# A change to a kernel

A Trainium2 kernel in raw Bass. Each change is traced through the code before it is run; then its result is given, and at the end why.

## The inputs

From the reference program:

~~~python
D_MODEL = 1024
BATCH = 1
SEQ = 256
DEPTH = 1
GRID_W = 64
CTX_LEN = 256
N_MIXERS = 2
N_HEADS = 16
HEAD_DIM = D_MODEL // N_HEADS
NA_MAX_ROWS = 8
NA_COLS = 16
POOL_SIZES = (2, 4, 8, 16)
N_POOL_GROUPS = len(POOL_SIZES)
POOL_GROUP_DIM = D_MODEL // N_POOL_GROUPS
N_EXPERTS = 32
TOP_K = 4
D_EXPERT = D_MODEL
SWIGLU_LIMIT = 7.0
SWIGLU_ALPHA = 1.702
RMS_EPS = 1e-6
N_ATTN_LAYERS = (DEPTH + N_MIXERS - 1) // N_MIXERS
N_POOL_LAYERS = DEPTH // N_MIXERS
kernel_name = 'hybrid_natten_pool_moe_dit'
_drawn_inputs = setup_inputs
def setup_inputs(seed: int = 0) -> dict:
    key = jax.random.key(seed)
    ks = jax.random.split(key, 20)
    f32 = jnp.float32
    D = D_MODEL
    nrm = lambda k, shape, s: jax.random.normal(k, shape, f32) * s
    return {
        'x': nrm(ks[0], (BATCH, SEQ, D), 1.0),
        'c': nrm(ks[1], (BATCH, D), 1.0),
        'ctx': nrm(ks[2], (BATCH, CTX_LEN, D), 1.0),
        'c_ctx': nrm(ks[3], (D,), 1.0),
        'ada_w': nrm(ks[4], (DEPTH, D, 6 * D), 0.5 * D ** -0.5),
        'ada_b': nrm(ks[5], (DEPTH, 6 * D), 0.02),
        'norm_g': 1.0 + nrm(ks[6], (DEPTH, 4, D), 0.05),
        'na_w_qkv': nrm(ks[7], (N_ATTN_LAYERS, D, 3 * D), D ** -0.5),
        'na_w_o': nrm(ks[8], (N_ATTN_LAYERS, D, D), D ** -0.5),
        'na_rpb': nrm(ks[9], (N_ATTN_LAYERS, N_HEADS, 2 * NA_MAX_ROWS - 1, 2 * NA_COLS - 1), 0.1),
        'pool_w': nrm(ks[10], (N_POOL_LAYERS, N_POOL_GROUPS, POOL_GROUP_DIM, POOL_GROUP_DIM), POOL_GROUP_DIM ** -0.5),
        'pool_b': nrm(ks[11], (N_POOL_LAYERS, N_POOL_GROUPS, POOL_GROUP_DIM), 0.02),
        'pool_scale': 1.0 + nrm(ks[12], (N_POOL_LAYERS, D), 0.1),
        'moe_w_router': nrm(ks[13], (DEPTH, D, N_EXPERTS), D ** -0.5),
        'moe_b_router': nrm(ks[14], (DEPTH, N_EXPERTS), 0.01),
        'moe_w_up': nrm(ks[15], (DEPTH, N_EXPERTS, D, 2 * D_EXPERT), D ** -0.5),
        'moe_b_up': nrm(ks[16], (DEPTH, N_EXPERTS, 2 * D_EXPERT), 0.02),
        'moe_w_down': nrm(ks[17], (DEPTH, N_EXPERTS, D_EXPERT, D), D_EXPERT ** -0.5),
        'moe_b_down': nrm(ks[18], (DEPTH, N_EXPERTS, D), 0.02),
    }
def setup_inputs(seed=0):
    import zlib
    import numpy as np
    out = dict(_drawn_inputs(seed))
    spreads = {}
    factors = {'na_rpb': 4.332, 'moe_b_up': 8.0, 'moe_b_down': 8.0, 'moe_b_router': 2.778}
    for name, (base, spread) in spreads.items():
        noise = np.random.default_rng([zlib.crc32(name.encode()), seed]).standard_normal(out[name].shape)
        drawn = base * np.exp(spread * noise) if base else spread * noise
        out[name] = __import__('jax').numpy.asarray(drawn.astype(out[name].dtype))
    for name, factor in factors.items():
        out[name] = (out[name] * factor).astype(out[name].dtype)
    return out
~~~

## The kernel

This version passes the check below. Parts that the changes do not touch are left out, as marked.

~~~python
from contextlib import ExitStack
import concourse.bass as bass
import numpy as np
from concourse import mybir
from concourse.alu_op_type import AluOpType as ALU
F32 = mybir.dt.float32
F32R = mybir.dt.float32r
BF16 = mybir.dt.bfloat16
I32 = mybir.dt.int32
ACT = mybir.ActivationFunctionType
AX = mybir.AxisListType
P = 128
D = 1024
TOK = 256
CTX = 256
KC = D // P
# ... lines 17 to 19 left out
E, TOPK = 32, 4
SLOTS = 64
MAX_EXTRA = (TOK * TOPK) // SLOTS - 1
# ... lines 23 to 28 stand in the diff
ADA0, QK, VV, ADA1, ADA2, WO, EXP = 0, 8, 16, 20, 28, 36, 40
PER, UPS = 6, 4
BIAS_SLOTS, BIAS_ROWS = 10, 6
def build(nc, x, c, ctx_in, c_ctx, ada_w, ada_b, norm_g, w_qkv, w_o, rpb, w_router, b_router,
          w_up, b_up, w_down, b_down, out):
    with ExitStack() as st:
        def sb(name, shape, dt=F32):
            return st.enter_context(nc.sbuf_tensor(name, shape, dt))
# ... lines 37 to 39 left out
        def sem(name):
            return st.enter_context(nc.semaphore(name))
        pair = [st.enter_context(nc.psum_tensor(f"pair{i}", [P, 2, HALF], F32)) for i in range(4)]
        bank = [pair[i // 2][:, i % 2, :] for i in range(8)]
# ... lines 44 to 50 left out
        hT_mem = sb("hT_mem", [P, KC * 512])
        hT = hT_mem[:, :].rearrange("p (k t) -> p k t", k=KC)
        oT = hT_mem[:, 0:2048].rearrange("p (k t) -> p k t", k=KC)
        acc = hT_mem[:, 2048:4096].rearrange("p (t d) -> p t d", t=2)
# ... lines 55 to 61 stand in the diff
        v_round = also("v_round", [P, 4 * D])
        v_mem = sb("v_mem", [P, 4 * D])
        v = v_mem[:, :].rearrange("p (t d) -> p t d", t=4)
        xT = v_mem[:, 0:512].rearrange("p (j s) -> p j s", j=4)
        glu = v_mem[:, 512:1024]
        lin = v_mem[:, 1024:1536]
        sig = v_mem[:, 1536:2048]
        act = v_mem[:, 2048:2560]
        aT = v_mem[:, 2560:3072].rearrange("p (j s) -> p j s", j=4)
# ... lines 71 to 76 stand in the diff
        for i in range(4):
            mod_high.append(also(f"mod_high{i}", [P, D]))
            mod.append(sb(f"mod{i}", [P, D]))
        gate1, shift2, scale2, gate2 = mod
        h_high = [m[:, :].rearrange("p (k t) -> p k t", k=2) for m in mod_high]
        probs_mem = mod[2], mod[3]
        probs = [m[:, 512 * i:512 * i + 512] for m in probs_mem for i in range(2)]
# ... lines 84 to 95 stand in the diff
        gT = pT_mem[0:E, 768:768 + TOK]
        comb = pT_mem[:, 512:768].rearrange("p (t a s) -> p t a s", t=2, a=2)
        w_high = [pT_high[:, :], gain_high[:, :]]
        ident = sb("ident", [P, P])
        ones = sb("ones", [P, P])
        before = sb("before", [P, P])
        sel = sb("sel", [P, 2, P])
        pmod = sb("pmod", [P, 1])
        slot_no = sb("slot_no", [P, 2, SLOTS])
        qcol = sb("qcol", [P, 1])
# ... lines 106 to 112 stand in the diff
        ssq3 = sb("ssq3", [P, 2])
        ssq4 = sb("ssq4", [P, 2])
        ms = sb("ms", [P, 8, 2])
        rstd = sb("rstd", [P, 8, 2])
        nmax = sb("nmax", [P, 2, 2])
        psum_p = sb("psum_p", [P, 2, 2])
        rinv = sb("rinv", [P, 2, 2])
        wr = sb("wr", [P, KC, E])
        br = sb("br", [P, E])
        bup = tokens[0:E, 0:2, :].rearrange("p a d -> p (a d)")
        xe = hT_mem[:, 0:HALF]
        bup_parts = tokens[:, 2, :].bitcast(BF16)[0:3 * E, :]
        bup_part = hT_mem[0:E, 2048:3072].bitcast(BF16)
        bdown = tokens[0:E, 3, :]
        rank_e, gate_e2 = small[:, 0:2, :], small[:, 4:6, :]
        rT, blocks, first = mod[1][0:E, 0:TOK], mod[1][0:E, 256:260], mod[1][0:E, 260:261]
        owner, base, place, inside = (mod[1][0:E, a:a + NCOL] for a in (320, 384, 448, 512))
        owner3 = mod[1][0:3 * E, 576:576 + NCOL]
        bsel = mod[1][0:3 * E, 640:640 + SLOTS // 2].bitcast(BF16)
        rank_col = sb("rank_col", [P, 2, NCOL])
        gate_col = sb("gate_col", [P, 2, NCOL])
        block_no = sb("block_no", [E, NCOL])
        whose_i = sb("whose_i", [1, NCOL], I32)
        ends_i = sb("ends_i", [1, E], I32)
# ... lines 137 to 141 left out
        in_g0, gcol_ready, cols_ready = sem("in_g0"), sem("gcol_ready"), sem("cols_ready")
        rowsT_done, mod_dve, mod_act = sem("rowsT_done"), sem("mod_dve"), sem("mod_act")
        in_c, in_adab, in_x, in_ctx = sem("in_c"), sem("in_adab"), sem("in_x"), sem("in_ctx")
        in_router, in_gain, in_res = sem("in_router"), sem("in_gain"), sem("in_res")
# ... lines 146 to 152 left out
        rows_ready, bc_done = sem("rows_ready"), sem("bc_done")
# ... lines 154 to 157 left out
        bias_ready, bias_used = sem("bias_ready"), sem("bias_used")
        s_done, max_ready, exp_ready = sem("s_done"), sem("max_ready"), sem("exp_ready")
# ... lines 160 to 166 stand in the diff
        gT_done, gT_ready = sem("gT_done"), sem("gT_ready")
        counts_done, blocks_ready, first_done = sem("counts_done"), sem("blocks_ready"), sem("first_done")
        owner_ready, rT_done, rT_ready, tables_done = sem("owner_ready"), sem("rT_done"), sem("rT_ready"), sem("tables_done")
        tables_ready, rank_ready, bsel_ready, bup_split = sem("tables_ready"), sem("rank_ready"), sem("bsel_ready"), sem("bup_split")
# ... lines 171 to 218 left out
        BC1 = [(0, 0), (0, 1), (0, 2), (0, 3)]
# ... lines 220 to 287 left out
        def _(pool):
            g = nc.gpsimd
            n = 0
# ... lines 291 to 297 stand in the diff
                pool.wait_ge(consts, 2 + j)
                g.iota(pmod[32 * j:32 * j + 32, :], [[0, 1]], base=0, channel_multiplier=1,
                       allow_small_or_imprecise_dtypes=True).then_inc(consts, 1)
            pool.wait_ge(consts, 6)
            g.iota(block_no[:, :], [[1, NCOL]], base=0, channel_multiplier=0,
                   allow_small_or_imprecise_dtypes=True).then_inc(consts, 1)
            pool.wait_ge(consts, 7)
            g.affine_select(out=ident[:, :], in_=ident[:, :], compare_op=ALU.not_equal, fill=1.0, base=0,
                            pattern=[[-1, P]], channel_multiplier=1).then_inc(consts, 1)
            g.affine_select(out=before[:, :], in_=ones[:, :], compare_op=ALU.is_gt, fill=0.0, base=0,
                            pattern=[[1, P]], channel_multiplier=-1).then_inc(consts, 1)
# ... lines 309 to 314 left out
            pool.dma_start(wr[:, :, :], w_router[0].rearrange("(k p) e -> p k e", p=P)).then_inc(in_router, 16)
            pool.dma_start(br[:, :], b_router[0:1, :].to_broadcast([P, E])).then_inc(in_router, 16)
# ... lines 317 to 326 left out
            g.tensor_scalar(qcol[:, :], qcol[:, :], -float(WIN // 2), 0.0, ALU.add, ALU.max).then_inc(pool_step, 1)
            pool.wait_ge(pool_step, 6)
            g.tensor_scalar(qcol[:, :], qcol[:, :], float(GRID_W - WIN), 0.0, ALU.min, ALU.add).then_inc(pool_step, 1)
            pool.wait_ge(pool_step, 7)
            g.tensor_scalar(wmask[:, :], wmask[:, :], qcol[:, 0:1], None, ALU.subtract).then_inc(pool_step, 1)
            pool.wait_ge(pool_step, 8)
            g.tensor_scalar(wtmp[:, 0, :], wmask[:, :], 0.0, NEG, ALU.is_lt, ALU.mult).then_inc(pool_step, 1)
            g.tensor_scalar(wtmp[:, 1, :], wmask[:, :], float(WIN - 1), NEG, ALU.is_gt, ALU.mult).then_inc(pool_step, 1)
            pool.wait_ge(pool_step, 10)
            g.tensor_tensor(wmask[:, :], wtmp[:, 0, :], wtmp[:, 1, :], ALU.add).then_inc(pool_step, 1)
            pool.wait_ge(pool_step, 11)
            for j in range(4):
                pool.wait_ge(ctx_high, j + 1)
                g.tensor_tensor(hT_low[:, 2 * j:2 * j + 2, TOK:2 * TOK], hT[:, 2 * j:2 * j + 2, TOK:2 * TOK],
                                h_high[j][:, :, TOK:2 * TOK], ALU.subtract).then_inc(ctx_split, 1)
            def gain_row(i):
# ... lines 343 to 346 left out
                pool.dma_start(gain[:, :], norm_g[0][i:i + 1, :].to_broadcast([P, D])).then_inc(in_gain, 16)
            def mask_bias(h):
# ... lines 349 to 351 left out
                g.tensor_tensor(rows8, rows8, wmask[:, :].unsqueeze(1).to_broadcast([P, BIAS_ROWS, GRID_W]),
                                ALU.add).then_inc(bias_ready, 1)
# ... lines 354 to 356 left out
            for m in range(DUOS):
                pool.wait_ge(sum_inv, m + 1)
                for j in range(2):
                    pr = probs[2 * (m % 2) + j]
                    g.tensor_scalar(pr, pr, rinv[:, m % 2, j:j + 1], 1.0, ALU.mult, ALU.mult).then_inc(prob_ready, 1)
# ... lines 362 to 371 left out
        def _(sc):
# ... lines 373 to 379 stand in the diff
            sc.wait_ge(in_c, 32)
# ... lines 381 to 387 stand in the diff
                sc.wait_ge(in_x if t < 2 else in_ctx, 16)
                s.activation(kT_mem[:, D * t:D * t + D], tokens[:, t, :], ACT.Square,
                             accum_out=ssq[:, t:t + 1]).then_inc(ssq_ready, 1)
            for i in range(8):
                sc.wait_ge(tr_done, i + 1)
                t, k0 = i // 2, 4 * (i % 2)
                s.activation(hT[:, k0:k0 + 4, P * t:P * t + P], bank[TR_BANK[i]][:, :].rearrange("p (k t) -> p k t", k=4),
                             ACT.Copy).then_inc(tr_act, 1)
# ... lines 396 to 402 left out
            for i in range(0, 24, 2):
                proj_here(sc, i)
                if i < 8:
                    s.activation(by_row(qT[:, i, :]), backwards(bank[i % 8][:, 0:TOK]), ACT.Copy, scale=HD ** -0.5).then_inc(proj_act, 1)
                elif i < 16:
                    s.activation(kT[:, i - 8, :], bank[i % 8][:, :], ACT.Copy).then_inc(proj_act, 1)
                else:
                    s.activation(v[:, (i - 16) // 2, 0:HALF], bank[i % 8][:, :], ACT.Copy).then_inc(proj_act, 1)
            def take_shift2(i):
                sc.wait_ge(bc_done, 2 + i + 1)
                s.activation(shift2[:, HALF * i:HALF * i + HALF], bank[7][:, :], ACT.Copy).then_inc(bc_act, 1)
# ... lines 414 to 420 left out
            def take_probsT(m):
# ... lines 422 to 425 left out
                s.activation(probsT[:, a:a + 2, :, :].rearrange("p u k t -> p (u k t)"),
                             pair[2][:, :, :].rearrange("p u c -> p (u c)"), ACT.Copy).then_inc(pT_ready, 1)
# ... lines 428 to 433 left out
            take_probsT(DUOS - 1)
# ... lines 435 to 440 stand in the diff
            sc.dma_start(bup, b_up[0]).then_inc(in_bup, 16)
            sc.dma_start(bdown, b_down[0]).then_inc(in_bdown, 16)
            for t in range(2):
                if t == 1:
                    sc.wait_ge(ssq_ready, 7)
                for i in range(2):
                    if (t, i) != (1, 1):
                        sc.wait_ge(wo_done, 2 * t + i + 1)
                    else:
# ... lines 450 to 466 stand in the diff
                s.activation(xe, bank[3][:, :], ACT.Copy).then_inc(xe_ready, 1)
            def take_xT(b):
                sc.wait_ge(xeT_done, b + 1)
                s.activation(xT, bank[3][:, :].rearrange("p (j s) -> p j s", j=4), ACT.Copy).then_inc(xT_ready, 1)
            take_xe(0)
            sc.wait_ge(gT_done, 1)
            s.activation(gT, bank[7][0:E, 0:TOK], ACT.Copy).then_inc(gT_ready, 1)
            take_xT(0)
            sc.wait_ge(rT_done, 1)
            s.activation(rT, bank[7][0:E, 0:TOK], ACT.Copy).then_inc(rT_ready, 1)
            def block_step(b, is_first=False):
# ... lines 478 to 483 left out
                s.activation(gate_slot, bank[4][:, TOK:TOK + 1], ACT.Copy).then_inc(slot_gates, 1)
                s.activation(combT, bank[4][:, 0:TOK].rearrange("p (t s) -> p t s", t=2), ACT.Copy).then_inc(combT_ready, 1)
                sc.wait_ge(aT_high, b + 1)
                s.activation(aT[:, 2:4, :], bank[4][:, 0:TOK].rearrange("p (j s) -> p j s", j=2),
                             ACT.Copy).then_inc(aT_act, 1)
# ... lines 489 to 491 left out
                s.activation(y_high, bank[2][:, :], ACT.Copy, scale=gate_slot).then_inc(y_ready, 1)
# ... lines 493 to 502 left out
        def _(ve):
            d = nc.vector
            steps = [0]
            def step(ins):
                ins.then_inc(dve_step, 1)
                steps[0] += 1
                ve.wait_ge(dve_step, steps[0])
            d.memset(adab[:, :, :], 0.0).then_inc(adab_zero, 1)
            d.memset(condT[:, :, :], 0.0).then_inc(cond_ready, 1)
            ve.wait_ge(c_sig, 1)
            d.tensor_tensor(csig, csig, crow, ALU.mult).then_inc(c_silu, 1)
# ... lines 514 to 517 left out
            def mean_squares(k, src, cols):
                d.tensor_scalar(ms[:, k, 0:cols], src, 1.0 / D, EPS, ALU.mult, ALU.add).then_inc(ms_ready, 1)
            for part in range(2):
# ... lines 521 to 523 left out
                for t in range(2 * part, 2 * part + 2):
                    d.tensor_scalar(tokens[:, t, :], tokens[:, t, :], rstd[:, part, t % 2:t % 2 + 1], None,
                                    ALU.mult).then_inc(mod_ready, 1)
            def take_rows(g):
                ve.wait_ge(ring_free, (ADA0, ADA1, ADA2)[g] + KC)
                if g == 0:
                    ve.wait_ge(in_adab, 32)
# ... lines 531 to 542 stand in the diff
            ve.wait_ge(cols_ready, 4)
            ve.wait_ge(tr_act, 8)
            def modulate_even(part, chunks=range(0, KC, 2)):
                for k in chunks:
                    h = hT[:, k, TOK * part:TOK * part + TOK]
                    d.tensor_scalar(h, h, scol[:, k % 4, k // 4, part:part + 1], hcol[:, k % 4, k // 4, part:part + 1],
                                    ALU.mult, ALU.add).then_inc(mod_dve, 1)
            def split_x(j):
# ... lines 551 to 554 left out
                d.tensor_tensor(hT_low[:, 2 * j:2 * j + 2, 0:TOK], h, h_high[j][:, :, 0:TOK], ALU.subtract).then_inc(x_split, 1)
# ... lines 556 to 559 left out
            def split_weights(s):
# ... lines 561 to 569 left out
                d.tensor_tensor(ring_low[:, slot, cols], w, w_high[s % 2], ALU.subtract).then_inc(w_split, 1)
            def take_projections(what):
                for i in range(8 * what + 1, 8 * what + 8, 2):
                    proj_here(ve, i)
                    if what == 0:
                        d.tensor_scalar(by_row(qT[:, i, :]), backwards(bank[i % 8][:, 0:TOK]), HD ** -0.5, None, ALU.mult).then_inc(proj_dve, 1)
                    elif what == 1:
                        d.tensor_copy(kT[:, i - 8, :], bank[i % 8][:, :]).then_inc(proj_dve, 1)
                    else:
                        d.tensor_copy(v[:, (i - 16) // 2, HALF:D], bank[i % 8][:, :]).then_inc(proj_dve, 1)
# ... lines 580 to 600 left out
            def make_gate1(i):
# ... lines 602 to 604 left out
                d.tensor_tensor(gate1[:, h], bank[7][:, :], gain[:, h], ALU.mult).then_inc(bc_dve, 1)
            def scores(m):
# ... lines 607 to 611 left out
                d.tensor_tensor(sl, sl, bias[:, b0:b0 + 2, 2 * GRID_W * (1 - t):2 * GRID_W * (1 - t) + 256], ALU.add).then_inc(bias_used, 1)
# ... lines 613 to 615 left out
                d.tensor_reduce(nmax[:, m % 2, :], pair[m % 2][:, :, :], AX.X, ALU.max, negate=True).then_inc(max_ready, 1)
            def invert(m):
# ... lines 618 to 620 left out
                d.reciprocal(rinv[:, m % 2, :], psum_p[:, m % 2, :]).then_inc(sum_inv, 1)
# ... lines 622 to 634 left out
                if m == ADA2_AT + 2:
                    take_rows(2)
# ... lines 637 to 642 stand in the diff
                h = slice(HALF * i, HALF * i + HALF)
                d.scalar_tensor_tensor(scale2[:, h], bank[i][:, :], 1.0, gain[:, h], ALU.add, ALU.mult).then_inc(bc_dve, 1)
            ve.wait_ge(in_bup, 16)
            step(d.tensor_copy(bup_parts[0:E, :], bup))
            step(d.tensor_tensor(bup, bup, bup_parts[0:E, :], ALU.subtract))
            step(d.tensor_copy(bup_part, bup))
            step(d.tensor_tensor(bup, bup, bup_part, ALU.subtract))
            d.tensor_copy(bup_parts[E:2 * E, :], bup_part)
            d.tensor_copy(bup_parts[2 * E:3 * E, :], bup).then_inc(bup_split, 1)
            ve.wait_ge(in_gain, 48)
            for i in range(2):
# ... lines 654 to 659 stand in the diff
                for i in range(2):
                    ve.wait_ge(ssq_ready, 5 + 3 * t + i)
                    h = slice(HALF * i, HALF * i + HALF)
                    d.tensor_tensor(tmp[:, t, h], bank[4 + 2 * t + i][:, :], gate1[:, h], ALU.mult).then_inc(mx_used, 1)
# ... lines 664 to 672 stand in the diff
                mean_squares(3 + 2 * t, ssq3[:, t:t + 1], 1)
# ... lines 674 to 706 stand in the diff
                ins.then_inc(pick_ready, 1)
            def make_comb(ranks, gates, b):
                for t in range(2):
                    d.tensor_scalar(comb[:, t, :, :], slot_no[:, :, :], ranks[:, t, bass.ds(b, 1)], None, ALU.is_equal)
                d.tensor_copy(gate_tok.unsqueeze(2), gates[:, :, bass.ds(b, 1)]).then_inc(comb_ready, 1)
# ... lines 712 to 717 stand in the diff
            step(d.tensor_scalar(blocks[:, 1:2], blocks[:, 3:4], float(2 * SLOTS), blocks[:, 0:1], ALU.is_gt, ALU.add))
            d.tensor_scalar(blocks[:, 2:3], blocks[:, 3:4], float(3 * SLOTS), blocks[:, 1:2], ALU.is_gt, ALU.add).then_inc(blocks_ready, 1)
            make_comb(rank_e, gate_e2, 0)
            ve.wait_ge(first_done, 1)
            ve.wait_ge(blocks_ready, 1)
            step(d.tensor_copy(first, bank[6][0:E, 0:1]))
            step(d.tensor_scalar(place, block_no[:, :], first, None, ALU.subtract))
            step(d.tensor_scalar(inside, place, blocks[:, 2:3], None, ALU.is_lt))
            step(d.scalar_tensor_tensor(owner, place, 0.0, inside, ALU.is_ge, ALU.mult))
            d.scalar_tensor_tensor(base, place, -float(SLOTS), owner, ALU.mult, ALU.mult).then_inc(owner_ready, 1)
# ... lines 728 to 738 left out
            def add_part(t, b, is_first=False, banks=(6, 7)):
                ve.wait_ge(part_done, b * 4 + (2 * t + 2))
                for n in range(2):
                    dst = acc[:, t, HALF * n:HALF * n + HALF]
                    if is_first:
                        d.tensor_copy(dst, bank[banks[n]][:, :]).then_inc(acc_done, 1)
                    else:
                        d.tensor_tensor(dst, dst, bank[banks[n]][:, :], ALU.add).then_inc(acc_done, 1)
            def block_step(b, is_first=False):
# ... lines 748 to 753 left out
                d.tensor_tensor(glu, glu, sig, ALU.mult).then_inc(pre_ready, 1)
# ... lines 755 to 758 left out
                d.scalar_tensor_tensor(act, lin, 1.0, glu, ALU.add, ALU.mult).then_inc(act_ready, 1)
# ... lines 760 to 769 left out
                d.scalar_tensor_tensor(y_low, bank[2][:, :], gate_slot, y_high, ALU.mult, ALU.subtract).then_inc(y_split, 1)
# ... lines 771 to 775 left out
            for t in range(2):
                add_part(t, last_block, banks=LAST_BANKS[t])
                ve.wait_ge(acc_done, last_block * 4 + (2 * t + 2))
                d.tensor_tensor(tmp[:, t, :], acc[:, t, :], gate2[:, :], ALU.mult).then_inc(gated, 1)
# ... lines 780 to 783 left out
                d.scalar_tensor_tensor(tmp[:, t, :], tmp[:, t, :], rstd[:, 6 + t, 0:1], x1[:, t, :],
                                       ALU.mult, ALU.add).then_inc(fin_ready, 1)
        @block.tensor
        def _(pe):
# ... lines 788 to 795 stand in the diff
                t, k0 = i // 2, 4 * (i % 2)
                pe.wait_ge(mod_ready, t + 1)
                if i >= 6:
                    pe.wait_ge(tr_act, i - 5)
                for j in range(4):
                    last = tr(bank[TR_BANK[i]][:, P * j:P * j + P], tokens[:, t, P * (k0 + j):P * (k0 + j) + P], ident[:, :])
                last.then_inc(tr_done, 1)
            def ada(g, b):
                for k in range(KC):
                    n = (ADA0, ADA1, ADA2)[g] + k
                    chunk_here(pe, n)
                    for j in range(4):
                        last = mm(bank[b][32 * j:32 * j + 32, :], condT[:, k, :], wchunk(n)[:, HALF * j:HALF * j + HALF],
                                  start=k == 0, stop=k == KC - 1)
                    last.then_inc(ring_free, 1)
# ... lines 811 to 824 stand in the diff
                pe.wait_ge(w_split, s + 1)
# ... lines 826 to 884 left out
            for m in range(DUOS):
# ... lines 886 to 892 left out
                if m in BC_AT:
                    i = BC_AT.index(m)
                    if i == 0:
                        pe.wait_ge(rows_ready, 2)
                        pe.wait_ge(dve_step, 1)
                    elif i < 3:
# ... lines 899 to 918 stand in the diff
                            last.then_inc(ring_free, 1)
# ... lines 920 to 946 stand in the diff
                    for n in range(2):
                        last = mm(bank[3][64 * n:64 * n + 64, :], pick[:, t, :], h2[:, t, HALF * n:HALF * n + HALF],
                                  start=t == 0, stop=t == 1)
                last.then_inc(gather_done, 1)
            def transpose_xe(b):
                pe.wait_ge(xe_ready, b + 1)
                for j in range(4):
                    c0 = 2 * P * (j // 2) + j % 2
                    last = tr(bank[3][:, P * j:P * j + P], xe[:, c0:c0 + 2 * P - 1:2], ident[:, :])
                last.then_inc(xeT_done, 1)
            gather(0)
            for t in range(2):
                last = mm(bank[6][0:E, 0:1], mask[:, t, :], ones[:, 0:1], start=t == 0, stop=t == 1)
            last.then_inc(counts_done, 1)
            pe.wait_ge(gates_ready, 2)
            for t in range(2):
# ... lines 963 to 969 stand in the diff
            last.then_inc(rT_done, 1)
            pe.wait_ge(blocks_ready, 1)
            mm(bank[6][0:E, 0:1], before[0:E, 0:E], blocks[:, 2:3], start=True, stop=True).then_inc(first_done, 1)
            def make_tables():
                pe.wait_ge(owner_ready, 1)
                pe.wait_ge(rT_ready, 1)
                mm(bank[6][0:1, 64:64 + NCOL], pmod[0:E, 0:1], owner, start=True, stop=True)
                mm(bank[6][0:1, 128:128 + E], blocks[:, 2:3], before[0:E, 0:E], start=True, stop=False)
# ... lines 978 to 1002 left out
            def block_step(b, e, is_first=False):
                def up(half, k):
                    w = expert_chunk(k // 2)[:, 2 * D * (k % 2):2 * D * (k % 2) + 2 * D]
                    for n in range(2):
                        c0 = D * half + HALF * n
# ... lines 1008 to 1010 left out
                def add_bias(half):
                    for n in range(2):
                        c0 = D * half + HALF * n
# ... lines 1014 to 1063 left out
                for k in range(KC):
                    half, j = k // 4, k % 4
# ... lines 1066 to 1098 left out
~~~

## The check

Each version is built for the chip and then run in the instruction-level simulator with its race detector on. The run must end, and the outputs must be finite and agree with the reference within bounds. A version can fail by a data race, a semaphore race, a deadlock, NaN or inf, wrong values, a read of memory that it has not written, or a refusal by the build. The simulator fills memory that was never written with NaN and refuses most reads of bytes that still belong to an earlier tile.

## Change 1, to the kernel above

~~~diff
--- before.py
+++ after.py
@@ -23,6 +23,7 @@
 NCOL = E + MAX_EXTRA + 1
 EPS = 1e-6
 NEG = -1.0e30
+NOT_A_LOGIT = -3.0e38
 LIMIT, ALPHA = 7.0, 1.702
 HALF = 512
 RING = 12
@@ -55,7 +56,7 @@
         kT_mem = sb("kT_mem", [P, KC * 512])
         kT = kT_mem[:, :].rearrange("p (k t) -> p k t", k=KC)
         x1 = kT_mem[:, 0:2048].rearrange("p (t d) -> p t d", t=2)
-        h2T = kT_mem[:, 2048:4096].rearrange("p (k t) -> p k t", k=KC)
+        x1T = kT_mem[:, 2048:4096].rearrange("p (k t) -> p k t", k=KC)
         q_mem = sb("q_mem", [P, KC * TOK])
         qT = q_mem[:, :].rearrange("p (k t) -> p k t", k=KC)
         h2 = q_mem[:, :].rearrange("p (t d) -> p t d", t=2)
@@ -71,6 +72,11 @@
         y_high, y_low = v_round[:, 3072:3584], hT_low_mem[:, 512:1024]
         combT = v_round[:, 3584:3840].rearrange("p (t s) -> p t s", t=2)
         gate_tok, gate_slot = v_mem[:, 3840:3842], v_mem[:, 3842:3843]
+        wr2 = v_mem[:, 3072:3328].rearrange("p (k e) -> p k e", k=KC)
+        wr_shift = v_mem[:, 3328:3584].rearrange("p (k e) -> p k e", k=KC)
+        part_logit = v_mem[:, 3584:3840].rearrange("p (t s) -> p t s", t=2)
+        logit0, wr_sum, ident4 = v_mem[:, 3872:3904], v_mem[:, 3904:3936], v_mem[:, 3968:4000]
+        scale2_col, shift2_col = v_mem[:, 3936:3944], v_mem[:, 3944:3952]
         tmp = v_mem[:, 0:2048].rearrange("p (t d) -> p t d", t=2)
         junk = v_mem[:, 2048:3072]
         mod_high, mod = [], []
@@ -84,12 +90,11 @@
         gain_high = also("gain_high", [P, D])
         gain = sb("gain", [P, D])
         adab = sb("adab", [P, 3, HALF])
-        rows = sb("rows", [P, HALF])
         pT_high = also("pT_high", [P, 1024])
         pT_mem = sb("pT_mem", [P, 1024])
         probsT = hT_mem[:, 2048:4096].rearrange("p (u k t) -> p u k t", u=4, k=4)
         wtmp = pT_mem[:, 0:2 * GRID_W].rearrange("p (i c) -> p i c", i=2)
-        grow = pT_mem[0:KC, 640:768]
+        grow = pT_mem[0:2 * KC, 640:768]
         crow, csig = pT_mem[0:2 * KC, 768:896], pT_mem[0:2 * KC, 896:1024]
         small = pT_mem[:, 0:12 * E].rearrange("p (i e) -> p i e", e=E)
         pick = pT_mem[:, 384:512].rearrange("p (t s) -> p t s", t=2)
@@ -106,7 +111,7 @@
         wmask = sb("wmask", [P, GRID_W])
         neghalf = sb("neghalf", [P, 1])
         condT = sb("condT", [P, KC, 32])
-        gcol = sb("gcol", [P, KC])
+        gcol = sb("gcol", [P, 2 * KC])
         scol, hcol = sb("scol", [P, 4, 2, 2]), sb("hcol", [P, 4, 2, 2])
         ssq = sb("ssq", [P, 4])
         ssq2 = sb("ssq2", [P, 2, 2])
@@ -160,7 +165,9 @@
         sum_inv, prob_ready, pT_done, pT_ready = sem("sum_inv"), sem("prob_ready"), sem("pT_done"), sem("pT_ready")
         o_done, o_ready = sem("o_done"), sem("o_ready")
         wo_done, x1_ready, h2_ready = sem("wo_done"), sem("x1_ready"), sem("h2_ready")
-        h2T_done, h2T_ready, logit_done = sem("h2T_done"), sem("h2T_ready"), sem("logit_done")
+        colsT_done, wr_ready, logit0_done, logit0_ready = sem("colsT_done"), sem("wr_ready"), sem("logit0_done"), sem("logit0_ready")
+        x1T_done, x1T_ready, logit_done = sem("x1T_done"), sem("x1T_ready"), sem("logit_done")
+        part_logit_done, part_logit_ready = sem("part_logit_done"), sem("part_logit_ready")
         mx_used = sem("mx_used")
         exp_gate_in, exp_gate = sem("exp_gate_in"), sem("exp_gate")
         mask_ready, gates_ready, rank_done = sem("mask_ready"), sem("gates_ready"), sem("rank_done")
@@ -291,7 +298,7 @@
             g.memset(ones[:, :], 1.0).then_inc(pool_step, 1)
             g.memset(ident[:, :], 0.0).then_inc(pool_step, 1)
             g.memset(neghalf[:, :], -0.5).then_inc(consts, 1)
-            g.iota(slot_no[:, :, :], [[0, 2], [1, SLOTS]], base=0, channel_multiplier=0,
+            g.iota(slot_no[:, :, :], [[0, 2], [1, SLOTS]], base=1, channel_multiplier=0,
                    allow_small_or_imprecise_dtypes=True).then_inc(consts, 1)
             pool.wait_ge(pool_step, 2)
             for j in range(4):
@@ -373,7 +380,8 @@
             s = nc.scalar
             sc.dma_start(crow[0:KC, :], c.rearrange("a (k p) -> (a k) p", p=P)).then_inc(in_c, 16)
             sc.dma_start(crow[KC:2 * KC, :], c_ctx.rearrange("(k p) -> k p", p=P)).then_inc(in_c, 16)
-            sc.dma_start(grow, norm_g[0][0:1, :].rearrange("a (k p) -> (a k) p", p=P)).then_inc(in_g0, 16)
+            sc.dma_start(grow[0:KC, :], norm_g[0][0:1, :].rearrange("a (k p) -> (a k) p", p=P)).then_inc(in_g0, 16)
+            sc.dma_start(grow[KC:2 * KC, :], norm_g[0][2:3, :].rearrange("a (k p) -> (a k) p", p=P)).then_inc(in_g0, 16)
             sc.wait_ge(adab_zero, 1)
             for r in range(2):
                 sc.dma_start(adab[r:r + 97:32, :, :], ada_b[0].rearrange("(g j n) -> j g n", g=3, j=4)).then_inc(in_adab, 16)
@@ -381,7 +389,7 @@
             s.activation(csig, crow, ACT.Sigmoid).then_inc(c_sig, 1)
             sc.wait_ge(c_T, 1)
             sc.wait_ge(cond_ready, 1)
-            s.activation(gcol[:, :], bank[1][:, 2 * KC:3 * KC], ACT.Copy).then_inc(gcol_ready, 1)
+            s.activation(gcol[:, :], bank[1][:, 2 * KC:4 * KC], ACT.Copy).then_inc(gcol_ready, 1)
             s.activation(condT[:, :, 0:2], bank[1][:, 0:2 * KC].rearrange("p (r k) -> p k r", r=2),
                          ACT.Copy).then_inc(cond_ready, 1)
             for t in range(4):
@@ -435,6 +443,14 @@
             def take_exp_gate(t):
                 sc.wait_ge(exp_gate_in, t + 1)
                 s.activation(small[:, 8 + t, :], small[:, t, :], ACT.Exp, bias=nmax[:, 0, t:t + 1]).then_inc(exp_gate, 1)
+            def take_x1T(t, half):
+                i = 2 * t + half
+                sc.wait_ge(x1T_done, i + 1)
+                s.activation(x1T[:, 4 * half:4 * half + 4, P * t:P * t + P], bank[i][:, :].rearrange("p (k t) -> p k t", k=4),
+                             ACT.Copy).then_inc(x1T_ready, 1)
+            def take_part_logit(t):
+                sc.wait_ge(part_logit_done, t + 1)
+                s.activation(part_logit[:, t, :], bank[4 + 2 * t][:, 0:P], ACT.Copy).then_inc(part_logit_ready, 1)
             sc.wait_ge(s_done, DUOS)
             sc.dma_start(x1, token_rows(x)).then_inc(in_res, 16)
             sc.wait_ge(bias_used, DUOS)
@@ -450,17 +466,17 @@
                         sc.wait_ge(ring_free, EXP)
                     s.activation(junk[:, HALF * i:HALF * i + HALF], bank[4 + 2 * t + i][:, :], ACT.Square,
                                  accum_out=ssq2[:, t, i:i + 1]).then_inc(ssq_ready, 1)
+                if t == 1:
+                    for half in range(2):
+                        take_x1T(0, half)
+                    take_part_logit(0)
                 sc.wait_ge(x1_ready, t + 1)
                 sc.wait_ge(ssq_ready, 6 + 3 * t)
                 s.activation(junk, x1[:, t, :], ACT.Square, accum_out=ssq3[:, t:t + 1]).then_inc(ssq_ready, 1)
-            for t in range(2):
-                for i in range(2 * t, 2 * t + 2):
-                    sc.wait_ge(h2T_done, i + 1)
-                    k0 = 4 * (i % 2)
-                    s.activation(h2T[:, k0:k0 + 4, P * t:P * t + P], bank[i][:, :].rearrange("p (k t) -> p k t", k=4),
-                                 ACT.Copy).then_inc(h2T_ready, 1)
-                if t == 1:
-                    take_exp_gate(0)
+            for half in range(2):
+                take_x1T(1, half)
+            take_part_logit(1)
+            take_exp_gate(0)
             take_exp_gate(1)
             def take_xe(b):
                 sc.wait_ge(gather_done, b + 1)
@@ -531,12 +547,13 @@
                 else:
                     ve.wait_ge(rowsT_done if g == 1 else bc_done, (1, 4)[g - 1])
                 b = (0, 7, 7)[g]
-                d.tensor_tensor(rows[:, :], bank[b][:, :], adab[:, g, :], ALU.add).then_inc(rows_ready, 1)
+                rows = adab[:, g, :]
+                d.tensor_tensor(rows, bank[b][:, :], rows, ALU.add).then_inc(rows_ready, 1)
             take_rows(0)
             ve.wait_ge(gcol_ready, 1)
             ve.wait_ge(rowsT_done, 1)
             cols = bank[1][:, :].rearrange("p (m j s) -> p m j s", m=4, j=4)
-            gains = gcol[:, :].rearrange("p (j m) -> p m j", m=4)
+            gains = gcol[:, 0:KC].rearrange("p (j m) -> p m j", m=4)
             for part in range(2):
                 d.scalar_tensor_tensor(scol[:, :, :, part], cols[:, :, 2:4, part], 1.0, gains, ALU.add, ALU.mult).then_inc(cols_ready, 1)
                 d.tensor_copy(hcol[:, :, :, part], cols[:, :, 0:2, part]).then_inc(cols_ready, 1)
@@ -637,6 +654,18 @@
             invert(DUOS - 1)
             take_o(HEADS // 2 - 2)
             take_o(HEADS // 2 - 1)
+            def scale_router():
+                ve.wait_ge(in_router, 32)
+                ve.wait_ge(colsT_done, 1)
+                columns = bank[7][:, 0:16].rearrange("p (g m j) -> p g m j", g=2, m=4)
+                d.tensor_copy(shift2_col.rearrange("p (j m) -> p m j", j=2), columns[:, 1, :, :])
+                step(d.scalar_tensor_tensor(scale2_col.rearrange("p (j m) -> p m j", j=2), columns[:, 0, :, :], 1.0,
+                                            gcol[:, KC:2 * KC].rearrange("p (j m) -> p m j", j=2), ALU.add, ALU.mult))
+                d.tensor_tensor(wr2, wr[:, :, :], scale2_col.unsqueeze(2).to_broadcast([P, KC, E]), ALU.mult).then_inc(wr_ready, 1)
+                step(d.tensor_tensor(wr_shift, wr[:, :, :], shift2_col.unsqueeze(2).to_broadcast([P, KC, E]), ALU.mult))
+                d.tensor_scalar(ident4, slot_no[:, 0, 0:E], pmod[:, 0:1], 1.0, ALU.subtract, ALU.is_equal)
+                d.tensor_reduce(wr_sum, wr_shift.rearrange("p k e -> p e k"), AX.X, ALU.add).then_inc(wr_ready, 1)
+            scale_router()
             ve.wait_ge(in_gain, 32)
             for i in range(2):
                 ve.wait_ge(bc_done, 4 + i + 1)
@@ -654,6 +683,17 @@
                 ve.wait_ge(bc_done, 6 + i + 1)
                 h = slice(HALF * i, HALF * i + HALF)
                 d.tensor_tensor(gate2[:, h], bank[2 + i][:, :], gain[:, h], ALU.mult).then_inc(bc_dve, 1)
+            logit, top, rest, gate_e, mask = (small[:, 2 * i:2 * i + 2, :] for i in (0, 1, 3, 4, 5))
+            def choose(t):
+                ve.wait_ge(logit_done, t + 1)
+                ve.wait_ge(logit0_ready, 1)
+                step(d.scalar_tensor_tensor(logit[:, t, :], bank[5 + 2 * t][:, 0:E], rstd[:, 3 + 2 * t, 0:1], logit0,
+                                            ALU.mult, ALU.add))
+                step(d.max(top[:, t, 0:8], logit[:, t, :]))
+                d.tensor_scalar(nmax[:, 0, t:t + 1], top[:, t, 0:1], -1.0, None, ALU.mult).then_inc(exp_gate_in, 1)
+                step(d.memset(top[:, t, TOPK:8], NOT_A_LOGIT))
+                step(d.match_replace(rest[:, t, :], top[:, t, 0:8], logit[:, t, :], NOT_A_LOGIT))
+                d.tensor_tensor(mask[:, t, :], rest[:, t, :], logit[:, t, :], ALU.not_equal).then_inc(mask_ready, 1)
             ve.wait_ge(in_res, 16)
             ve.wait_ge(bc_dve, 6)
             for t in range(2):
@@ -664,9 +704,14 @@
                 step(d.tensor_tensor(ssq2[:, t, 0:1], ssq2[:, t, 0:1], ssq2[:, t, 1:2], ALU.add))
                 mean_squares(2 + 2 * t, ssq2[:, t, 0:1], 1)
                 ve.wait_ge(mx_used, 2 * t + 2)
+                if t == 1:
+                    ve.wait_ge(logit0_done, 1)
+                    d.tensor_tensor(logit0, bank[3][:, 0:E], br[:, :], ALU.add).then_inc(logit0_ready, 1)
                 ve.wait_ge(rstd_ready, 3 + 2 * t)
                 d.scalar_tensor_tensor(x1[:, t, :], tmp[:, t, :], rstd[:, 2 + 2 * t, 0:1], x1[:, t, :],
                                        ALU.mult, ALU.add).then_inc(x1_ready, 1)
+                if t == 1:
+                    choose(0)
                 ve.wait_ge(x1_ready, t + 1)
                 step(d.tensor_tensor(h2[:, t, :], x1[:, t, :], scale2[:, :], ALU.mult))
                 ve.wait_ge(ssq_ready, 7 + 3 * t)
@@ -674,33 +719,11 @@
                 ve.wait_ge(rstd_ready, 4 + 2 * t)
                 d.scalar_tensor_tensor(h2[:, t, :], h2[:, t, :], rstd[:, 3 + 2 * t, 0:1], shift2[:, :],
                                        ALU.mult, ALU.add).then_inc(h2_ready, 1)
-            logit, top, over, tie, gate_e, mask = (small[:, 2 * i:2 * i + 2, :] for i in range(6))
-            ve.wait_ge(in_router, 32)
-            for t in range(2):
-                ve.wait_ge(logit_done, t + 1)
-                step(d.tensor_tensor(logit[:, t, :], bank[4 + t][:, 0:E], br[:, :], ALU.add))
-                step(d.max(top[:, t, 0:8], logit[:, t, :]))
-                d.tensor_scalar(nmax[:, 0, t:t + 1], top[:, t, 0:1], -1.0, None, ALU.mult).then_inc(exp_gate_in, 1)
-                d.tensor_scalar(over[:, t, :], logit[:, t, :], top[:, t, TOPK - 1:TOPK], None, ALU.is_gt)
-                step(d.tensor_scalar(tie[:, t, :], logit[:, t, :], top[:, t, TOPK - 1:TOPK], None, ALU.is_equal))
-                step(d.tensor_reduce(top[:, t, 8:9], over[:, t, :], AX.X, ALU.add, negate=True))
-                d.tensor_scalar(top[:, t, 9:10], top[:, t, 8:9], float(TOPK), None, ALU.add)
-                step(d.tensor_tensor_scan(mask[:, t, :], ones[:, 0:E], tie[:, t, :], 0.0, ALU.mult, ALU.add))
-                step(d.tensor_scalar(mask[:, t, :], mask[:, t, :], top[:, t, 9:10], None, ALU.is_le))
-                step(d.tensor_tensor(mask[:, t, :], mask[:, t, :], tie[:, t, :], ALU.mult))
-                d.tensor_tensor(mask[:, t, :], mask[:, t, :], over[:, t, :], ALU.add).then_inc(mask_ready, 1)
-                ve.wait_ge(mask_ready, t + 1)
-                ve.wait_ge(exp_gate, t + 1)
-                step(d.tensor_tensor(gate_e[:, t, :], gate_e[:, t, :], mask[:, t, :], ALU.mult))
-                step(d.tensor_reduce(top[:, t, 10:11], gate_e[:, t, :], AX.X, ALU.add))
-                step(d.reciprocal(top[:, t, 11:12], top[:, t, 10:11]))
-                d.tensor_scalar(gate_e2[:, t, :], gate_e[:, t, :], top[:, t, 11:12], None, ALU.mult).then_inc(gates_ready, 1)
-            ve.wait_ge(gates_ready, 2)
+            choose(1)
             ve.wait_ge(rank_done, 1)
-            for t in range(2):
-                step(d.scalar_tensor_tensor(rank_e[:, t, :], bank[6][:, E * t:E * t + E], 1.0, mask[:, t, :], ALU.add, ALU.mult))
-                d.tensor_scalar(rank_e[:, t, :], rank_e[:, t, :], -1.0, None, ALU.add).then_inc(rank_ready, 1)
-            ve.wait_ge(rank_ready, 2)
+            d.scalar_tensor_tensor(rank_e, bank[0][:, 0:2 * E].rearrange("p (t e) -> p t e", t=2), 1.0, mask, ALU.add,
+                                   ALU.mult).then_inc(rank_ready, 1)
+            ve.wait_ge(rank_ready, 1)
             def make_pick(ranks, b):
                 for t in range(2):
                     ins = d.tensor_scalar(pick[:, t, :], slot_no[:, 0, :], ranks[:, t, bass.ds(b, 1)], None, ALU.is_equal)
@@ -712,6 +735,14 @@
             def make_bsel(b):
                 d.tensor_copy(bsel, owner3[:, bass.ds(b, 1)].to_broadcast([3 * E, SLOTS])).then_inc(bsel_ready, 1)
             make_pick(rank_e, 0)
+            for t in range(2):
+                ve.wait_ge(mask_ready, t + 1)
+                ve.wait_ge(exp_gate, t + 1)
+                step(d.tensor_tensor(gate_e[:, t, :], gate_e[:, t, :], mask[:, t, :], ALU.mult))
+                step(d.tensor_reduce(top[:, t, 10:11], gate_e[:, t, :], AX.X, ALU.add))
+                step(d.reciprocal(top[:, t, 11:12], top[:, t, 10:11]))
+                d.tensor_scalar(gate_e2[:, t, :], gate_e[:, t, :], top[:, t, 11:12], None, ALU.mult).then_inc(gates_ready, 1)
+            ve.wait_ge(gates_ready, 2)
             ve.wait_ge(counts_done, 1)
             step(d.tensor_copy(blocks[:, 3:4], bank[6][0:E, 0:1]))
             step(d.tensor_scalar(blocks[:, 0:1], blocks[:, 3:4], float(SLOTS), 1.0, ALU.is_gt, ALU.add))
@@ -788,8 +819,8 @@
             mm, tr = nc.tensor.matmul, nc.tensor.transpose
             pe.wait_ge(consts, 9)
             pe.wait_ge(c_silu, 1)
-            pe.wait_ge(in_g0, 16)
-            tr(bank[1][:, 2 * KC:3 * KC], grow, ident[0:KC, 0:KC])
+            pe.wait_ge(in_g0, 32)
+            tr(bank[1][:, 2 * KC:4 * KC], grow, ident[0:2 * KC, 0:2 * KC])
             tr(bank[1][:, 0:2 * KC], csig, ident[0:2 * KC, 0:2 * KC]).then_inc(c_T, 1)
             pe.wait_ge(cond_ready, 2)
             def transpose_tokens(i):
@@ -811,14 +842,14 @@
                     if g == 0:
                         for i in {3: (0, 1), 4: (2, 3), 6: (4, 5), 7: (6, 7)}.get(k, ()):
                             transpose_tokens(i)
-            def broadcast(jobs, banks):
+            def broadcast(g, jobs, banks):
                 for (r, j), b in zip(jobs, banks):
-                    mm(bank[b][:, :], sel[32 * j:32 * j + 32, r, :], rows[32 * j:32 * j + 32, :],
+                    mm(bank[b][:, :], sel[32 * j:32 * j + 32, r, :], adab[32 * j:32 * j + 32, g, :],
                        start=True, stop=True).then_inc(bc_done, 1)
             ada(0, 0)
             pe.wait_ge(rows_ready, 1)
             for m in range(4):
-                last = tr(bank[1][:, P * m:P * m + P], rows[:, P * m:P * m + P], ident[:, :])
+                last = tr(bank[1][:, P * m:P * m + P], adab[:, 0, P * m:P * m + P], ident[:, :])
             last.then_inc(rowsT_done, 1)
             for s in range(24):
                 what, k = s // KC, s % KC
@@ -899,20 +930,28 @@
                         pe.wait_ge(bc_dve, i)
                     else:
                         pe.wait_ge(bc_act, 1)
-                    broadcast(BC1[i:i + 1], [7])
+                    broadcast(1, BC1[i:i + 1], [7])
                 if m >= 2:
                     mix(m - 2)
             transpose_probs(DUOS - 1)
             mix(DUOS - 2)
             mix(DUOS - 1)
             pe.wait_ge(rows_ready, 3)
-            broadcast(BC1, range(4))
+            broadcast(2, BC1, range(4))
+            for i, (g, row) in enumerate(((2, 0), (1, 64))):
+                for m in range(4):
+                    c0 = 8 * i + 2 * m
+                    last = mm(bank[7][:, c0:c0 + 2], adab[:, g, P * m:P * m + P], ident[:, row:row + 33:32],
+                              start=True, stop=True)
+            last.then_inc(colsT_done, 1)
             pe.wait_ge(o_ready, HEADS // 2)
             for t in range(2):
                 for i in range(2):
                     for k in range(KC):
                         if t == 0 and i == 0 and k % 2 == 0:
                             chunk_here(pe, WO + k // 2)
+                        if t == 1 and i == 1 and k == 0:
+                            pe.wait_ge(wr_ready, 1)
                         last = mm(bank[4 + 2 * t + i][:, :], oT[:, k, P * t:P * t + P],
                                   wpair(WO, k)[:, HALF * i:HALF * i + HALF], start=k == 0, stop=k == KC - 1)
                         if t == 1 and i == 1 and k % 2 == 1:
@@ -920,27 +959,34 @@
                     if (t, i) != (1, 1):
                         last.then_inc(wo_done, 1)
             pe.wait_ge(bc_dve, 6)
-            pe.wait_ge(in_router, 32)
+            pe.wait_ge(wr_ready, 2)
+            mm(bank[3][:, 0:E], ones[:, :], wr_sum, start=True, stop=True).then_inc(logit0_done, 1)
             for t in range(2):
-                pe.wait_ge(h2_ready, t + 1)
+                pe.wait_ge(x1_ready, t + 1)
+                if t == 1:
+                    pe.wait_ge(logit0_ready, 1)
                 for i in range(2 * t, 2 * t + 2):
                     for j in range(4):
                         k = 4 * (i % 2) + j
-                        last = tr(bank[i][:, P * j:P * j + P], h2[:, t, P * k:P * k + P], ident[:, :])
-                    last.then_inc(h2T_done, 1)
+                        last = tr(bank[i][:, P * j:P * j + P], x1[:, t, P * k:P * k + P], ident[:, :])
+                    last.then_inc(x1T_done, 1)
                 pe.wait_ge(mx_used, 2 * t + 2)
-                for k in range(KC):
-                    if k % 4 == 0:
-                        pe.wait_ge(h2T_ready, 2 * t + k // 4 + 1)
-                    last = mm(bank[4 + t][:, 0:E], h2T[:, k, P * t:P * t + P], wr[:, k, :], start=k == 0, stop=k == KC - 1)
-                last.then_inc(logit_done, 1)
+                for half in range(2):
+                    pe.wait_ge(x1T_ready, 2 * t + half + 1)
+                    for j in range(4):
+                        k = 4 * half + j
+                        last = mm(bank[4 + 2 * t][32 * j:32 * j + 32, 0:P], wr2[:, k, :], x1T[:, k, P * t:P * t + P],
+                                  start=half == 0, stop=half == 1)
+                last.then_inc(part_logit_done, 1)
+                pe.wait_ge(part_logit_ready, t + 1)
+                mm(bank[5 + 2 * t][:, 0:E], part_logit[:, t, :], ident4, start=True, stop=True).then_inc(logit_done, 1)
+            mask = small[:, 10:12, :]
+            pe.wait_ge(mask_ready, 1)
+            mm(bank[0][:, 0:E], before[:, :], mask[:, 0, :], start=True, stop=True)
+            mm(bank[0][:, E:2 * E], ones[:, :], mask[:, 0, :], start=True, stop=False)
             pe.wait_ge(mask_ready, 2)
-            mask = small[:, 10:12, :]
-            mm(bank[6][:, 0:E], before[:, :], mask[:, 0, :], start=True, stop=True)
-            mm(bank[6][:, E:2 * E], before[:, :], mask[:, 1, :], start=True, stop=False)
-            mm(bank[6][:, E:2 * E], ones[:, :], mask[:, 0, :], start=False, stop=True)
-            mm(bank[6][:, 2 * E:3 * E], ones[:, :], mask[:, 0, :], start=True, stop=False)
-            mm(bank[6][:, 2 * E:3 * E], ones[:, :], mask[:, 1, :], start=False, stop=True).then_inc(rank_done, 1)
+            mm(bank[0][:, E:2 * E], before[:, :], mask[:, 1, :], start=False, stop=True).then_inc(rank_done, 1)
+            pe.wait_ge(h2_ready, 2)
             def gather(b):
                 pe.wait_ge(pick_ready, b + 1)
                 for t in range(2):
@@ -963,7 +1009,7 @@
                 last = tr(bank[7][0:E, P * t:P * t + P], gate_e2[:, t, :], ident[:, :])
             last.then_inc(gT_done, 1)
             transpose_xe(0)
-            pe.wait_ge(rank_ready, 2)
+            pe.wait_ge(rank_ready, 1)
             pe.wait_ge(gT_ready, 1)
             for t in range(2):
                 last = tr(bank[7][0:E, P * t:P * t + P], rank_e[:, t, :], ident[:, :])
~~~

### Trace

1. The diff in order.
   - `NOT_A_LOGIT` is added, and `h2T` becomes `x1T` in the same bytes.
   - `v_mem` columns 3072:4000 gain `wr2`, `wr_shift`, `part_logit`, `logit0`, `wr_sum`, `ident4` and two column tables.
   - `rows` goes, and `adab[:, g, :]` takes its place. `grow` and `gcol` double.
   - New semaphores: colsT, wr, logit0, x1T, part_logit.
   - `slot_no` starts at 1.
   - The scalar queue gains a second `grow` DMA, `take_x1T` and `take_part_logit`, with the exp gates last.
   - The vector queue gains `scale_router` and `choose`. The old mask block goes, ranks move ahead of gates, and the gate normalisation moves behind `make_pick`.
   - The tensor queue gains the column matmuls (bank 7), logit0 (bank 3), x1 transposes (banks 0 to 3), partial logits (banks 4, 6), logits (banks 5, 7) and ranks in bank 0.

2. Is `grow` complete when transposed? Two DMAs each add 16 and `pe.wait_ge(in_g0, 32)` needs both. The output `bank[1][:, 16:32]` lies beside `0:16`, and `gcol` has 16 columns. `gains` takes 0:8. The second half is `norm_g[0][2:3]`, ready by the earlier `gcol_ready` wait. Closed.

3. Does adding in place into `adab` lose data? Each g owns its plane. `take_rows(2)` writes plane 2, so plane 1 survives until the late column matmuls. The unused partitions hold the zeroed bias plus products of zeroed `condT` columns, which are finite. The planes are read after `rows_ready` 1, 2 and 3.

4. Do the column matmuls pick the right rows? `ident[:, row:row+33:32]` selects 0 and 32 for g=2 (scale2), and 64 and 96 for g=1 (shift2). The position is 8i+2m+j, and the view `(g m j)` matches. The destination `(j m)` gives k = 4j+m, which is channel 512j+128m+p. Bank 7 is reused by the output projection only after `wr_ready` 1, and that increment follows both vector reads of the columns. Earlier readers of bank 7 are guarded in lines that are left out; `rows_ready` 3 at least follows the vector read of the third adaptation.

5. The algebra. The logit is rstd·(x1·(scale2·wr)) + shift2·wr + br. `wr_sum` is multiplied by `ones` and so summed over partitions into bank 3. For the partial logits, quadrant j sums k=j and k=4+j: `start` at half 0 and `stop` at half 1. Four quadrants of one bank have separate written bits, as the Trainium skill's PSUM page states. `ident4` is (e+1-p%32)==1, hence e==p%32, and it folds the four quadrants. The values are right.

6. Do the new `v_mem` names collide? wr2 is 3072:3328, wr_shift 3328:3584, part_logit 3584:3840, logit0 3872:3904, wr_sum 3904:3936, the columns 3936:3952, ident4 3968:4000. `tmp` and `junk` end at 3072 and `gate_tok` and `gate_slot` end at 3843. V was read by the mixes, and `scale_router` follows the last `take_o`. There is no overlap among live tiles.

7. Is there a circular wait? The tensor queue at t=0 needs `x1_ready` 1, then `x1T_ready` 1 and 2. The scalar queue supplies these after its t=1 squares, whose projections were issued earlier. It then copies partial logit 0. The vector queue computes logit0 (its matmul is already issued), sets `x1_ready` 2, then runs `choose(0)` on `logit_done` 1. The tensor queue at t=1 wants `logit0_ready` and `x1_ready` 2, both set by then. The `ssq_ready` values stay 5, 6, 7, 8, 9, 10. No cycle appears.

8. PSUM reuse. Bank 3 is retransposed after `logit0_ready`. Banks 4 and 6 are overwritten after the `mx_used` waits, and `x1_ready` carries their squares through rstd. Bank 6 counts follow `part_logit_ready` 2. Bank 0 ranks follow the x1T copies. Bank 7 gate transposes follow `gates_ready` 2, behind the vector read of logit 1. Closed.

9. One-based slots. An unchosen token has rank 0 and matches no slot in 1:65. A chosen one has 1 and up. Extra blocks add -64·place, giving 1 to 64 again. In `choose`, top entries 4:8 become -3.0e38, so only four logits are replaced, and `not_equal` marks them. `nmax` reads top entry 0, which the memset leaves alone. This agrees in value.

10. Slots of `small`. `logit` is slots 0 and 1, `top` 2 and 3, `rest` 6 and 7, `gate_e` 8 and 9, `mask` 10 and 11. The untouched line `rank_e, gate_e2 = small[:, 0:2, :], small[:, 4:6, :]` puts `rank_e` on the logits' bytes. The scalar queue reads them: `s.activation(small[:, 8 + t, :], small[:, t, :], ACT.Exp, ...)`. Is that read finished before `rank_e` is written?

11. In the earlier version `ve.wait_ge(exp_gate, t + 1)` and `gates_ready` 2 stood before the `rank_e` write. Now the vector queue does `choose(1)`, `ve.wait_ge(rank_done, 1)`, then writes `rank_e` over both slots, and the `exp_gate` waits come only after `make_pick`. What could carry the order through `rank_done`? The tensor queue increments it after `mask_ready` 1 and 2, both vector increments. The last scalar increment it needs is `part_logit_ready` 2, issued ahead of `take_exp_gate(0)`. For t=1 the exponential starts on `exp_gate_in` 2, and no completion of it reaches the vector queue before the write. `exp_gate` 1 is equally unwaited. The Pool queue's rstd waits precede this point. The architecture page of the Trainium skill says engines run in parallel and synchronise only through semaphores, so a scalar read of columns 0:64 of `pT_mem` and a vector write of the same columns are unordered.

12. Does timing hide it? The exponential likely ends before the rank matmuls do, so the values may well be right, yet no semaphore establishes that order. The gather itself waits for `h2_ready` 2 and `pick_ready`, so it adds nothing for this pair.

13. Weighing. Algebra, bank reuse, column layout and waits elsewhere close on printed lines. The one open place is the `rank_e` write against the `Exp` read of the logits, on every schedule unordered. The race detector should report it first, as a data race.

Verdict before the run: it fails with a data race (chance of passing: 6 in 100).

### Result

The version failed with a data race.

~~~text
RaceCondition: Single-core race (core 0)
WRITE(pT_mem) without proper synchronization with prior op READ(pT_mem) which is Activation instruction #107, but this WRITE is only synchronized with Activation instructions through #106.
Prior Instruction I-623 : ACT Activation wait:S[exp_gate_in]>=1 out=[dt.float32@pT_mem_set+256:[[1024, 128], [1, 32]]] in=[dt.float32@pT_mem_set:[[1024, 128], [1, 32]], dt.float32@nmax_set:[[4, 128], [1, 1]], 1, 0] func=ActivationFunctionType.Exp  update:S[exp_gate]++1
Current Instruction I-1161 : DVE TensorScalarPtr wait:S[rank_done]>=1 out=[dt.float32@pT_mem_set:[[1024, 128], [1, 64]]] in=[dt.float32@pair0_set:[[1024, 128], [1, 64]], 1, dt.float32@pT_mem_set+320:[[1024, 128], [1, 64]]] op0=AluOpType.add reverse0=False op1=AluOpType.mult reverse1=False apply_transpose=False is_tensor_scalar_addr=False is_scalar_tensor_tensor=True is_tensor_tensor_scan=False negate_second_output=False  update:S[rank_ready]++1
~~~

## Trying a fix

Steps 10 and 11 found this. I-623 is `take_exp_gate(0)` (`exp_gate_in` 1), reading `pT_mem` 0:32. I-1161 is the `rank_e` write over 0:64, held only by `rank_done`. The second exponential reads 32:64 equally unguarded, so the write needs `exp_gate` 2.

~~~diff
--- before.py
+++ after.py
@@ -722,4 +722,5 @@
             choose(1)
             ve.wait_ge(rank_done, 1)
+            ve.wait_ge(exp_gate, 2)
             d.scalar_tensor_tensor(rank_e, bank[0][:, 0:2 * E].rearrange("p (t e) -> p t e", t=2), 1.0, mask, ALU.add,
                                    ALU.mult).then_inc(rank_ready, 1)
~~~

`exp_gate` 2 follows both exponentials on the scalar queue, so both logit slots are free before `rank_e` covers them. No cycle arises: both exponentials need `exp_gate_in` 2 at most, which `choose(1)` gives before the new wait, and `part_logit_ready` 2 does not depend on the vector queue beyond it. The later `exp_gate` waits become redundant. The remaining risk is a second fault in later or left-out lines that this race hid. Chance of passing: 85 in 100.

The patched version passed the check.

The run confirms that the wait for `exp_gate` 2 removes the reported race, and that the race hid no second fault that the check finds; the patched version was not run on a chip. It cures the fault: both exponentials now end before `rank_e` covers their inputs. It gives up the overlap of the `rank_e` write, and of the vector work behind it, with those exponentials. The wait could equally stand just before `ve.wait_ge(rank_done, 1)`, after `choose(1)`.

## Why change 1 failed

The deciding rule is that engines are ordered only by semaphores, so a wait protects the accesses that its chain of increments covers and no later ones. It comes from the Trainium skill's architecture page. Before the change `ve.wait_ge(exp_gate, t + 1)` stood ahead of this write and protected the logits. A chip has the same hazard: a late `Exp` would read ranks as logits. Whether its timing ever allows that was not run.

The trace in hindsight. The forecast before the first run was right. Steps 10 and 11 decided it: the slots of `small` were laid out, then the moved `exp_gate` waits were followed through `rank_done`. The message names the t=0 read; the trace covered both t=0 and t=1.

The bank 7 guards of step 4, the extra-block offsets of step 9 and the Pool waits of step 11 rest partly on left-out lines. Step 12 on timing is a guess, not run. The patched version's pass bears out the values, the PSUM reuse and the absence of deadlock in steps 2 to 9 for the simulator only.

To carry over. When a change moves a wait on another engine's completion later in a queue, list every access that now precedes it and check, through aliased names of the same buffer, whether that engine may still touch those bytes, with a write on at least one side (in PSUM, whether it may still touch the same bank and quadrant at all, reads included). Follow the remaining semaphore chain to the exact last instruction it covers on that engine.
